# A change to a kernel

A Trainium2 kernel in raw Bass. Each change is traced through the code before it is run; then its result is given, and at the end why.

## The inputs

From the reference program:

~~~python
D_MODEL = 1024
BATCH = 1
SEQ = 128
DEPTH = 2
DEC_BATCH = 1
DEC_SEQ = 256
PAST_LEN = 128
GRID_W = 64
EPS = 1e-6
CONV_CH = 512
CONV_WIDTH = 31
N_Q_HEADS = 8
N_KV_HEADS = 2
Q_PER_KV = N_Q_HEADS // N_KV_HEADS
HEAD_DIM = 128
Q_BLOCK = 128
ROPE_THETA = 10000.0
ATTN_WIDTH = N_Q_HEADS * HEAD_DIM
KV_WIDTH = N_KV_HEADS * HEAD_DIM
IN0_WIDTH = 2 * CONV_CH + ATTN_WIDTH + 2 * KV_WIDTH
OUT0_WIDTH = CONV_CH + ATTN_WIDTH
SPLIT0 = [CONV_CH, 2 * CONV_CH, 2 * CONV_CH + ATTN_WIDTH, 2 * CONV_CH + ATTN_WIDTH + KV_WIDTH]
RET_HEADS = 8
RET_DK = 128
RET_DV = 256
RET_CHUNK = 128
RET_QK_WIDTH = RET_HEADS * RET_DK
RET_V_WIDTH = RET_HEADS * RET_DV
IN1_WIDTH = 2 * RET_QK_WIDTH + 3 * RET_V_WIDTH
SPLIT1 = [RET_QK_WIDTH, 2 * RET_QK_WIDTH, 2 * RET_QK_WIDTH + RET_V_WIDTH, 2 * RET_QK_WIDTH + 2 * RET_V_WIDTH]
N_GROUPS = 4
EXPERTS_PER_GROUP = 4
N_EXPERTS = N_GROUPS * EXPERTS_PER_GROUP
EXPERT_FF = 512
TOP_K = 2
~~~

The reference program's inputs, by name, type and shape:

~~~text
x_prompt: float32 [1, 128, 1024]
x_sample: float32 [1, 256, 1024]
cache_k0: float32 [1, 2, 128, 128]
cache_v0: float32 [1, 2, 128, 128]
state_ret_fwd1: float32 [1, 8, 128, 256]
state_ret_bwd1: float32 [1, 8, 128, 256]
c: float32 [1, 1024]
c_ctx: float32 [1024]
norm_mix_g0: float32 [1024]
mod_w0: float32 [1024, 6144]
mod_b0: float32 [6144]
in_w0: float32 [1024, 2560]
conv_w0: float32 [31, 512]
conv_b0: float32 [512]
conv_norm_g0: float32 [512]
conv_norm_b0: float32 [512]
q_norm_g0: float32 [128]
k_norm_g0: float32 [128]
out_w0: float32 [1536, 1024]
norm_ffn_g0: float32 [1024]
moe_grp_w0: float32 [1024, 4]
moe_grp_b0: float32 [4]
moe_rtr_w0: float32 [4, 1024, 4]
moe_rtr_b0: float32 [4, 4]
moe_w_gate0: float32 [16, 1024, 512]
moe_w_up0: float32 [16, 1024, 512]
moe_w_down0: float32 [16, 512, 1024]
norm_mix_g1: float32 [1024]
mod_w1: float32 [1024, 6144]
mod_b1: float32 [6144]
in_w1: float32 [1024, 8192]
ret_decay_fwd1: float32 [8]
ret_decay_bwd1: float32 [8]
out_w1: float32 [2048, 1024]
norm_ffn_g1: float32 [1024]
moe_grp_w1: float32 [1024, 4]
moe_grp_b1: float32 [4]
moe_rtr_w1: float32 [4, 1024, 4]
moe_rtr_b1: float32 [4, 4]
moe_w_gate1: float32 [16, 1024, 512]
moe_w_up1: float32 [16, 1024, 512]
moe_w_down1: float32 [16, 512, 1024]
final_norm_g: float32 [1024]
~~~

## The kernel

This version passes the check below. Parts that the changes do not touch are left out, as marked.

~~~python
from contextlib import ExitStack
import numpy as np
import concourse.bass as bass
from concourse import mybir
F32 = mybir.dt.float32
I32 = mybir.dt.int32
U32 = mybir.dt.uint32
ALU = mybir.AluOpType
ACT = mybir.ActivationFunctionType
AX = mybir.AxisListType.X
P = 128
D = 1024
KD = D // P
TT = 3
NT = TT * P
# ... lines 16 to 34 left out
PAIRS = NE // 2
FF = 512
CAP = 64
OVC = CAP // 2
OVS = (NT - CAP) // OVC
MORE = 10
DIRECT = PAIRS - 2
BY_ROWS = (4, 5)
UROWS = 2 * OVC
# ... lines 44 to 48 left out
C_ONE, C_IOTA, C_UPPER = 142, 270, 334
# ... lines 50 to 102 left out
HALF = 256
# ... lines 104 to 112 left out
def plan_stream():
# ... lines 114 to 117 left out
    use = [("mod", 0, c) for c in range(MODS)] + [("in", 0, 0), ("in", 0, 1)]
# ... lines 119 to 121 left out
    first = sorted(set(use), key=use.index)
    done = {key: max(n for n, k in enumerate(use) if k == key) for key in first}
    held = [None] * 5
    for key in first:
# ... lines 126 to 134 left out
    for n, (kind, layer, c) in enumerate(seen):
# ... lines 136 to 138 left out
INDEX = {key: i for i, key in enumerate(STREAM)}
# ... lines 140 to 147 left out
        JOBS[(1, _s, _t)] = len(JOBS) + 1
JOBS0 = 2 * CB + 3 * TT
MOD_COLS = (5, 0)
FIRST_MOD, FIRST_COLS = 6, 0
def mod_bank(g):
    return 6 + g % 2 if g < 4 else 1 + g % 2
FIRST_BANKS = ((1, 2, 3), (7, 4, 5))
# ... lines 155 to 163 stand in the diff
    if s in NORM_BANKS:
        return NORM_BANKS[s][t] + half
    if s == 0:
        return FIRST_BANKS[half][t]
    return SECOND_BANKS[t][half]
def sel_count(l, p):
    return sum(BY_ROWS[:l]) + p + 1
# ... lines 171 to 177 left out
def unit_counts(l, p):
    n, d = OVS * (PAIRS * l + p), OVS * (2 * l + max(p - DIRECT, 0))
    return [n * STEPS[0][i] + d * (STEPS[1][i] - STEPS[0][i]) for i in range(3)] + [n - d, (OVS + 1) * (PAIRS * l + p)]
PLAIN = ("q0",)
STEPS1 = [st for kind, st, t in RET if kind == "job" and t == 0 and st not in PLAIN]
PAIR_NO = {st: n for n, st in enumerate(STEPS1)}
# ... lines 184 to 192 left out
UNTIL = {e: n for n, e in enumerate(SHARED)}
COPIED = [e for e in JOB_EVENTS if e[2] == 0 or e[1] in PLAIN or (e[1][0] in "fb" and e[2] == 2)]
COPY_NO = {e: n + 1 for n, e in enumerate(COPIED)}
OUT_NO = {e: n + 1 for n, e in enumerate(OUT_EVENTS)}
ROPE_NO = {e: n + 1 for n, e in enumerate(ROPES)}
ROPED = {e: sum(r in RET[:RET.index(e)] for r in ROPES) for e in OUT_EVENTS}
LAST_JOB = JOBS[(1,) + JOB_EVENTS[-1][1:]]
def backbone_kernel(nc, x_in, cst, par, fgain, cache_k, cache_v, st_in, mod_w, in_w, out_w, w_gate,
                    w_up, w_down, y_out, new_k, new_v, st_out):
    with ExitStack() as ctx:
# ... lines 203 to 206 left out
        PS = ctx.enter_context(nc.psum_tensor("PS", [P, 8, 512], F32))
# ... lines 208 to 210 left out
        gate_row = sb("gate_row", [P, 2, D])
        C = sb("C", [P, C_ALL])
# ... lines 213 to 223 left out
        ident, ones = C[:, C_ID:C_ID + P], C[:, C_ONE:C_ONE + P]
        eps = C[:, C_EPS:C_EPS + 1]
        iota_cap = C[:, C_IOTA:C_IOTA + CAP]
# ... lines 227 to 231 left out
        def cutter(*areas):
            left = [[a, 0, n] for a, n in areas]
            def take(*shape):
# ... lines 235 to 241 left out
                return v.rearrange(f"p ({' '.join(names)}) -> p {' '.join(names)}", **dict(zip(names, shape)))
            return take
        hd = [nc.dram_tensor(f"hd{l}", [NT, D], F32).ap() for l in range(2)]
        yd = nc.dram_tensor("yd", [YROWS + OVS * UROWS, D], F32).ap()
# ... lines 246 to 248 left out
        h, G, hid, hidT = m(TT, D), m(2, D), m(FF), m(4, P)
        sel, sel_ov = m(TT, P), m(TT, P)
# ... lines 251 to 254 left out
        wl, wl2, there = m(TT, 4), m(TT, 4), m(2, TT)
        xn = h
        parts = ysb[:, 0:NT].rearrange("p (a b) -> p a b", a=TT)
        diag_f = G.rearrange("p a b -> p (a b)").rearrange("p (c k j) -> p c k j", c=2, k=KD)
        hc = cutter((hT.rearrange("p a b -> p (a b)"), KD * NT))
        gT, gT_ov, y_ov = hc(KD, P), hc(KD, P), hc(D)
# ... lines 261 to 267 stand in the diff
        y1, y2 = ([[back[l][:, c, :], back[l][:, 2 + c, :], G[:, c, :]] for l in range(2)] for c in range(2))
        fg = slot(MOE_SLOTS[1][0])[:, 0:D]
        a0 = cutter((area, AREA))
        apad, cv, tmp2 = a0(CB, APAD), a0(CB, CVN), a0(2, HQK, HD)
        modrow, qk = a0(2, 512), a0(TT, HQK, HD)
        vv = a0(4, KH, HD)
        kT = a0(KH, 4, P)
        kc = a0(KH, HD)
        qT, ctap = a0(QH, NT), a0(2, CVN)
        oT = slot(5)[:, 0:QH * NT].rearrange("p (a b) -> p a b", a=QH)
        diag_0 = slot(5)[:, 0:2 * D].rearrange("p (c k j) -> p c k j", c=2, k=KD)
# ... lines 279 to 282 left out
        sig = tm[:, 0:CB * NT].rearrange("p (a b) -> p a b", a=CB)
        pr = tm[:, 0:3 * NT].rearrange("p (a b) -> p a b", a=3)
        prT = tm[:, 3 * NT:5 * NT].rearrange("p (a b) -> p a b", a=2)
        z = qk.rearrange("p a b c -> p (a b c)")[:, 0:TT * CONV].rearrange("p (a b) -> p a b", a=TT)
        aT = apad.rearrange("p a b -> p (a b)")[:, 0:CB * NT].rearrange("p (a b) -> p a b", a=CB)
        s45 = cutter((ring[:, 4 * SLOT:6 * SLOT], 2 * SLOT))
        sg1, v1 = [s45(2, TT, 512)], [s45(TT, 512)]
        k1T, q1T = s45(4, NT), s45(4, NT)
# ... lines 291 to 301 left out
        mixT, mix, stout, rtmp = a1(4, NT), a1(TT, DV), a1(2, DV), a1(2, 512)
# ... lines 303 to 310 left out
        sumsq, rms, xn_ready, xnT_mm, hT_dve, hT_act, x_ready = map(sem, (
            "sumsq", "rms", "xn_ready", "xnT_mm", "hT_dve", "hT_act", "x_ready"))
        diag_ready, gate_mm, gate_copied, proj_mm, out_slot, out_mm, out_add = map(sem, (
# ... lines 314 to 323 left out
        sel_ready, idx_mm, idx_ready, h_stored, gath_mm, gath_copied, egate_mm, eup_mm, silu_done, hid_ready = map(sem, (
            "sel_ready", "idx_mm", "idx_ready", "h_stored", "gath_mm", "gath_copied", "egate_mm", "eup_mm", "silu_done",
            "hid_ready"))
        hidT_mm, hidT_copied, down_mm, y_copied, pair_stored, rows_ready, y1_scaled = map(sem, (
# ... lines 328 to 335 left out
        yd_filled, combined, selw_ready, selT_mm, selT_copied, y_gated, scat_mm, x_added = map(sem, (
# ... lines 337 to 341 left out
        ov_pe, ov_act, ov_dve, ov_key, ov_stored = map(sem, ("ov_pe", "ov_act", "ov_dve", "ov_key", "ov_stored"))
        ov_picks = sem("ov_picks")
# ... lines 344 to 361 left out
        def cnd(t):
            return 0 if t == 0 else 1
# ... lines 364 to 384 left out
        def _(sp):
# ... lines 386 to 416 left out
            for i, (kind, l, c) in enumerate(STREAM):
# ... lines 418 to 435 left out
                else:
                    if c == 0:
                        sp.wait_ge(x_ready, TT * (2 * l + 1))
# ... lines 439 to 453 left out
        def _(pe):
# ... lines 455 to 553 left out
            for b in range(CB):
                glu_part(0, b, range(4, KD)).then_inc(proj_mm, 1)
# ... lines 556 to 558 left out
            for n in range(3 * TT):
# ... lines 560 to 573 left out
                if n == 8:
                    pe.wait_ge(gate_copied, 2)
# ... lines 576 to 592 left out
            pe.wait_ge(gate_copied, 4)
# ... lines 594 to 665 left out
            def experts(l):
# ... lines 667 to 714 left out
                def up(j, p, half_mm):
                    W = [[], []]
                    for half in range(2):
                        w = here(6 * p + 2 * j + half)
                        if j == 0:
                            pe.wait_ge(gath_copied, 2 * (base + p) + half + 1)
# ... lines 721 to 726 left out
                        W = [W[e] + w[e] for e in range(2)]
                    return mm, W
                def hid_turn():
                    for i in range(4):
                        mm = pe.transpose(PS[:, 4, i * P:(i + 1) * P], hid[:, i * P:(i + 1) * P], ident)
                    return mm
                def down(p):
                    W = [[], []]
                    for part in range(2):
# ... lines 736 to 746 left out
                        W = [W[e] + w[e] for e in range(2)]
                    return W
# ... lines 749 to 752 left out
                            mm = pe.matmul(PS[:, 2 + half, i * P:(i + 1) * P], h[:, t, k * P:(k + 1) * P],
                                           pick[:, t, :], start=t == 0, stop=t == TT - 1)
                    return mm
                def turn_picks(pick):
                    for t in range(TT):
                        mm = pe.transpose(PS[:, 7, t * P:(t + 1) * P], pick[:, t, :], ident)
# ... lines 759 to 772 stand in the diff
                    for k in range(4):
                        for half in range(2):
                            for e in range(2):
                                o = 64 * half + OVC * e
# ... lines 777 to 792 stand in the diff
                        pe.wait_ge(ov_dve, c + 1)
                        turn_picks(sel_ov).then_inc(ov_pe, 1)
                    pe.wait_ge(ov_dve, c + (1 if p < DIRECT else 2))
# ... lines 796 to 813 stand in the diff
                    da, db, dc = STEPS[direct]
                    d = 2 * l + p - DIRECT
                    if p == 2:
                        pe.wait_ge(gate_copied, 4 * s + 4)
                    mm, W = up(0, p, gate_half)
                    mm.then_inc(egate_mm, 1)
                    mm, w = up(1, p, up_half)
                    mm.then_inc(eup_mm, 1)
                    W += w
                    next_tokens(p, 0)
                    if direct:
                        need(pe, x_added, 6 * d)
                        need(pe, ov_dve, c)
# ... lines 827 to 830 left out
                    n = pe.value_load(counts[0:1, p:p + 1], min_val=0, max_val=NT)
# ... lines 832 to 835 left out
                        token_rows(p + 3)
                    if p == 1:
                        gate_rows(s, (0, 1, 2, 3), [0])
                        pe.wait_ge(gath_copied, 2 * g + 4)
                        gate_rows(s, (0, 1, 2, 3), [1])
                    pe.wait_ge(hidT_copied, g + 1)
# ... lines 842 to 848 stand in the diff
                        for n6 in range(2 * TT):
                            if n6 < 3 or n6 == 4:
# ... lines 851 to 870 stand in the diff
                                    pe.nop()
                            pe.nop()
                    pe.nop()
                pe.wait_ge(sel_ready, sel_count(l, 0))
                gather(0, sel).then_inc(gath_mm, 1)
                pe.wait_ge(counts_ready, l + 1)
# ... lines 877 to 899 left out
            def product(n, j, lhs, rhs):
                for k in range(4):
                    mm = pe.matmul(PS[:, n % 3, j * HALF:(j + 1) * HALF], lhs(k), rhs(k), start=k == 0, stop=k == 3)
                return mm
            for ev in RET:
# ... lines 905 to 908 left out
                if kind == "job" and ev not in UNTIL:
                    w, m = wslot(INDEX[("in", 1, a)]), PAIR_NO[a]
                    first, second, third = (UNTIL[("prod", a, i)] for i in range(3))
                    if b == 1:
                        bank_free(first)
                        product(first, 0, lambda k: hT[:, k, cols(1)], lambda k: w[:, k, 0:HALF])
                        product(first, 1, lambda k: hT[:, 4 + k, cols(1)], lambda k: w[:, 4 + k, 0:HALF]).then_inc(prod_mm, 1)
# ... lines 916 to 921 left out
                        product(first, 0, lambda k: hsum[:, 2, k, :], lambda k: term[:, 2, k, :]).then_inc(proj_mm, 1)
                    else:
                        pe.wait_ge(term_ready, 4 * m + 4)
                        product(second, 1, lambda k: hT[:, 4 + k, cols(2)], lambda k: term[:, 3, k, :]).then_inc(prod_mm, 1)
# ... lines 926 to 929 left out
                elif kind == "job":
                    i = INDEX[("in", 1, a)]
                    arrived(pe, i)
                    if a == "q0":
                        if b == 1:
                            turn_tile(2, 2)
                        elif b == 0:
                            pe.wait_ge(x_ready, 2 * TT)
# ... lines 938 to 951 left out
                elif kind == "turn":
                    if a == 0:
                        pe.wait_ge(gate_copied, 12)
# ... lines 955 to 1009 left out
        def _(act):
            def first_copy(h):
                act.wait_ge(mod_mm, 2 * h + 2)
                act.activation(modrow[:, 1 - h, :], PS[:, FIRST_MOD, :], ACT.Copy).then_inc(mod_copied, 1)
            def mod_copies(l, chunks):
                for c in chunks:
                    if c % MODS == MODS - 1:
# ... lines 1017 to 1019 left out
                        act.activation(modrow[:, g % 2, :], PS[:, mod_bank(g), :], ACT.Copy).then_inc(mod_copied, 1)
            def preload(func):
                act.activation(stat[:, 62:63], eps, func)
            def norm_stats(s, t):
# ... lines 1024 to 1027 left out
                else:
                    act.wait_ge(x_ready, TT * (s - 1) + t + 1)
# ... lines 1030 to 1032 left out
            def last_stats(s):
# ... lines 1034 to 1038 left out
                act.wait_ge(x_ready, TT * s)
# ... lines 1040 to 1073 left out
            def gate_copies(s, banks, rows=range(4)):
                for i in rows:
                    act.wait_ge(gate_mm, 4 * s + i + 1)
                    act.activation(gate_row[:, i // 2, (i % 2) * 512:(i % 2) * 512 + 512],
                                   PS[:, banks[i % len(banks)], :], ACT.Copy).then_inc(gate_copied, 1)
            act.sem_inc(ov_stored, 16)
# ... lines 1080 to 1091 left out
            for b in range(CB):
                act.wait_ge(proj_mm, JOBS[(0, 1, b)])
                act.activation(sig[:, b, :], PS[:, GLU_BANK[1][b], 0:NT], ACT.Sigmoid).then_inc(sig_done, 1)
# ... lines 1095 to 1137 left out
            for u in range(TT * QH + 3):
# ... lines 1139 to 1146 left out
                if 2 <= u < TT * QH + 2:
# ... lines 1148 to 1150 left out
                    act.activation(prT[:, w % 2, 0:n], PS[:, 5 + w % 2, 0:n], ACT.Copy).then_inc(prT_copied, 1)
                if u >= 3 and (u - 3) % 4 == 3:
                    g = (u - 3) // 4
                    act.wait_ge(o_mm, g + 1)
                    act.activation(oT[:, 4 * (g % 2):4 * (g % 2) + 4, cols(g // 2)],
                                   PS[:, 7, :].rearrange("p (a b) -> p a b", a=4),
                                   ACT.Copy).then_inc(o_copied, 1)
# ... lines 1158 to 1167 left out
            def experts(l):
# ... lines 1169 to 1171 left out
                act.activation(parts.rearrange("p a b -> p (a b)"), PS[:, 3, 0:NT], ACT.Copy).then_inc(router_copied, 1)
                for i in range(6):
                    act.wait_ge(hback_mm, 6 * l + i + 1)
                    act.activation(h[:, i // 2, (i % 2) * 512:(i % 2) * 512 + 512], PS[:, BACK_TO_H[s][i // 2] + i % 2, :],
                                   ACT.Copy).then_inc(h_copied, 1)
# ... lines 1177 to 1181 left out
                def copy2(dst, bank):
                    for half in range(2):
                        a = act.activation(dst[:, half * 512:half * 512 + 512], PS[:, bank + half, :], ACT.Copy)
                    return a
                def gathered(p, half):
                    act.wait_ge(gath_mm, 2 * (base + p) + half + 1)
                    act.activation(gT[:, 4 * half:4 * half + 4, :].rearrange("p a b -> p (a b)"), PS[:, 2 + half, :],
                                   ACT.Copy).then_inc(gath_copied, 1)
                def store(src, at, landed):
# ... lines 1191 to 1218 stand in the diff
                    act.activation(y1[l][t], y1[l][t], ACT.Identity, scale=there[:, 0, t:t + 1]).then_inc(y1_scaled, 1)
                def pair(p):
                    g, direct = base + p, p >= DIRECT
                    a, b, c, o, _ = unit_counts(l, p)
                    da, db, dc = STEPS[direct]
                    d = 2 * l + p - DIRECT
                    n = act.value_load(counts[0:1, p:p + 1], min_val=0, max_val=NT)
# ... lines 1226 to 1228 left out
                    with act.If(n < CAP + 1):
                        act.wait_ge(gate_half, g + 1)
                        act.sem_inc(expert_free[0], 1)
                        act.wait_ge(egate_mm, g + 1)
                        act.sem_inc(expert_free[0], 1)
                        act.activation(sgate, PS[:, 0, :], ACT.Silu).then_inc(silu_done, 1)
                        act.wait_ge(up_half, g + 1)
                        act.sem_inc(expert_free[1], 1)
                        act.wait_ge(eup_mm, g + 1)
                        act.sem_inc(expert_free[1], 1)
# ... lines 1239 to 1243 left out
                    if direct:
                        act.wait_ge(selT_mm, d + 1)
                        act.activation(selT.rearrange("p a b -> p (a b)"), PS[:, 7, 0:NT], ACT.Copy).then_inc(selT_copied, 1)
                    act.wait_ge(hidT_mm, g + 1)
                    act.activation(hidT.rearrange("p a b -> p (a b)"), PS[:, 4, :], ACT.Copy).then_inc(hidT_copied, 1)
# ... lines 1249 to 1257 left out
                    else:
                        need(act, pair_stored, 16 * (DIRECT * l + p))
                        for half in range(2):
                            act.wait_ge(down_mm, 2 * g + half + 1)
                            act.activation(ysb[:, half * 512:half * 512 + 512], PS[:, 5 + half, :],
                                           ACT.Copy).then_inc(y_copied, 1)
                        act.wait_ge(y_copied, 2 * (DIRECT * l + p) + 2)
# ... lines 1265 to 1267 left out
                        act.wait_ge(ov_stored, 32 * o + 16)
                        store(ysb, at, pair_stored)
                    with act.If(n > CAP):
                        unit(p, a, b, at + P, 32 * o + 16, n, CAP + OVC + 1)
                        with act.If(n < CAP + OVC + 1):
                            act.wait_ge(ov_act, b + db)
                            act.sem_inc(ov_act, db * (OVS - 1))
                            if not direct:
                                act.sem_inc(ov_pe, da * (OVS - 1))
                                act.wait_ge(ov_stored, 32 * o + 48)
                                act.sem_inc(ov_stored, 32 * (OVS - 1))
                        with act.Else():
                            with act.Fori(1, OVS) as u:
# ... lines 1281 to 1283 left out
                                with act.Else():
                                    act.wait_ge(ov_act, u * db + b)
                                    act.sem_inc(ov_act, db)
                                    if not direct:
                                        act.wait_ge(ov_stored, u * 32 + 32 * o + 16)
                                        act.sem_inc(ov_stored, 32)
                                act.nop()
                        act.sem_inc(expert_free[2], 2)
                    with act.Else():
                        need(act, ov_act, b)
                        act.sem_inc(ov_act, db * OVS)
                        if not direct:
                            act.wait_ge(ov_stored, 32 * o + 16)
                            act.sem_inc(ov_stored, 32 * OVS)
# ... lines 1298 to 1308 left out
            def copy_products(a):
# ... lines 1310 to 1320 left out
                act.activation(products, PS[:, UNTIL[("prod", a, 0)] % 3, :], ACT.Copy).then_inc(prod_copied, 1)
                act.wait_ge(proj_mm, JOBS[(1, a, 1)])
                act.activation(target(a)[:, 1024 + HALF:1536], PS[:, UNTIL[("prod", a, 0)] % 3, 0:HALF],
                               ACT.Copy).then_inc(prod_copied, 1)
# ... lines 1325 to 1340 left out
            for ev in RET:
# ... lines 1342 to 1348 left out
                elif kind == "job" and ev in COPY_NO:
                    act.wait_ge(proj_mm, JOBS[(1, a, b)])
                    bank, part = UNTIL[ev] % 3, int(a[1])
                    if a == "f1" and b == 0:
                        act.wait_ge(gate_mm, 12)
                    if a[0] == "q":
                        need(act, mix_ready, 4 * part)
                        if part == 0:
                            act.wait_ge(gate_copied, 8)
# ... lines 1358 to 1365 left out
                    act.activation(dst[:, b, :], PS[:, bank, :],
                                   ACT.Silu if a[0] in "fb" else ACT.Copy).then_inc(job_copied, 1)
                elif kind == "gate":
                    gate_copies(2, [3, 4, 5, 6])
                elif kind == "turn":
                    for t in range(TT):
                        for j, dst in enumerate((q1T, k1T)):
                            act.wait_ge(turn_mm, 6 * a + 2 * t + j + 1)
                            act.activation(dst[:, :, cols(t)], PS[:, 3 + j, :].rearrange("p (a b) -> p a b", a=4),
                                           ACT.Copy, scale=DK ** -0.5 if j else 1.0).then_inc(turn_copied, 1)
                elif kind == "A":
                    act.wait_ge(rA_mm, 3 * a + 2)
                    need(act, state_out, 32 * a)
                    act.activation(stout.rearrange("p a b -> p (a b)"), PS[:, 4, :], ACT.Copy).then_inc(stout_ready, 1)
# ... lines 1380 to 1394 left out
                elif kind == "C":
# ... lines 1396 to 1404 left out
                    act.activation(mixT[:, o:o + 2, cols(2)], PS[:, 7, 0:2 * P].rearrange("p (a b) -> p a b", a=2),
                                   ACT.Copy).then_inc(mixT_copied, 1)
# ... lines 1407 to 1415 left out
        def _(pool):
# ... lines 1417 to 1430 left out
            def experts(l):
# ... lines 1432 to 1436 left out
                pool.wait_ge(gate_copied, 8 * l + 8)
# ... lines 1438 to 1445 left out
                pool.wait_ge(pair_stored, 16 * DIRECT * (l + 1))
                pool.wait_ge(ov_stored, 32 * OVS * DIRECT * (l + 1) + 16)
                pool.wait_ge(expert_free[2], 2 * (base + DIRECT))
# ... lines 1449 to 1454 left out
            for i in range(MORE):
                pool.dma_start(yd[(DIRECT + i) * P:(DIRECT + i + 1) * P, :], C[:, 0:D]).then_inc(yd_filled, 16)
# ... lines 1457 to 1475 left out
        def _(dve):
# ... lines 1477 to 1572 left out
            last = [None] * 3
            def conv_tap(b, j):
# ... lines 1575 to 1578 left out
                else:
                    dve.wait_ge(dve_chain, last[b])
# ... lines 1581 to 1660 left out
            dve.wait_ge(gate_copied, 4)
            for i in range(6):
# ... lines 1663 to 1669 left out
                if half:
                    i.then_inc(x_ready, 1)
# ... lines 1672 to 1677 left out
            def experts(l):
# ... lines 1679 to 1729 left out
                def more_picks(p, count, step):
                    keys = key[:, :, 2 * p:2 * p + 2]
                    dve.tensor_scalar(keys, keys, -float(step), None, ALU.add).then_inc(ov_key, 1)
                    dve.wait_ge(ov_key, count)
                    dve.tensor_tensor(sel_ov[:, :, 0:UROWS].rearrange("p t (e c) -> p t e c", e=2),
                                      keys.unsqueeze(3).to_broadcast([P, TT, 2, OVC]),
                                      iota_cap[:, 0:OVC].unsqueeze(1).unsqueeze(1).to_broadcast([P, TT, 2, OVC]),
                                      ALU.is_equal).then_inc(ov_picks, 1)
# ... lines 1738 to 1761 left out
                link(dve.tensor_tensor(over, key48.unsqueeze(2).to_broadcast([P, TT * NE, OVS]),
                                       steps.unsqueeze(1).to_broadcast([P, TT * NE, OVS]), ALU.is_gt))
                land = C[:, C_LAND:C_LAND + 2 * OVS].rearrange("p (e u) -> p e u", e=2)
                over2 = over.rearrange("p (a e) u -> p a e u", e=2)
                link(dve.tensor_tensor(over2, over2, land.unsqueeze(1).to_broadcast([P, TT * PAIRS, 2, OVS]), ALU.mult))
# ... lines 1767 to 1774 left out
                kept = 2 * DIRECT
# ... lines 1776 to 1786 left out
                def back_to_x(t):
# ... lines 1788 to 1790 left out
                    link(dve.tensor_tensor(y1[l][t], y1[l][t], gate_row[:, cnd(t), :], ALU.mult))
                    dve.tensor_tensor(x[:, t, :], x[:, t, :], y1[l][t], ALU.add).then_inc(combined, 1)
                    dve.wait_ge(combined, TT * l + t + 1)
                def gated():
                    for half in range(2):
                        for c in range(2):
                            yield half, c, dve.tensor_tensor(ygate[c][:, half * 512:half * 512 + 512], PS[:, 5 + half, :],
                                                             gate_row[:, c, half * 512:half * 512 + 512], ALU.mult)
# ... lines 1799 to 1805 stand in the diff
                    d = 2 * l + p - DIRECT
                    da, db, dc = STEPS[direct]
                    n = dve.value_load(counts[0:1, p:p + 1], min_val=0, max_val=NT)
                    if BY_ROWS[l] <= p + 3 < PAIRS:
                        picks(p + 3, sel_ov).then_inc(early_ready, 1)
                    if p + 1 <= DIRECT:
# ... lines 1812 to 1814 left out
                        elif p + 1 == DIRECT:
                            link(picks(p + 1, sel))
                            weighted(p + 1, sel).then_inc(selw_ready, 1)
                    elif last:
# ... lines 1819 to 1824 left out
                        dve.wait_ge(expert_free[0], 2 * base + 1)
                        gate_diag(s)
                    dve.wait_ge(silu_done, g + 1)
                    dve.wait_ge(eup_mm, g + 1)
                    dve.tensor_tensor(hid, sgate, PS[:, 1, :], ALU.mult).then_inc(hid_ready, 1)
                    if last:
# ... lines 1831 to 1841 stand in the diff
                            if half == 0 and k == 1:
                                dve.wait_ge(down_mm, 2 * g + 2)
                    def unit(a, b, c):
# ... lines 1845 to 1889 stand in the diff
                                    dve.sem_inc(ov_dve, dc)
                                    dve.wait_ge(ov_picks, u + e + 1)
# ... lines 1892 to 1901 stand in the diff
                        dve.sem_inc(expert_free[2], 1)
                        if direct:
                            for n6 in range(2 * TT):
                                dve.wait_ge(scat_mm, 6 * d + n6 + 1)
                                add(p, n6).then_inc(x_added, 1)
                                if last and BACK[n6][1]:
                                    dve.wait_ge(x_added, 6 * d + n6 + 1)
                                    dve.sem_inc(x_ready, 1)
                        need(dve, ov_dve, c)
                        dve.sem_inc(ov_dve, dc * OVS)
                        need(dve, ov_picks, e)
                        dve.sem_inc(ov_picks, OVS + 1)
                        need(dve, ov_key, e)
                        dve.sem_inc(ov_key, OVS + 1)
                    if direct and not last:
                        dve.wait_ge(x_added, 6 * d + 6)
# ... lines 1918 to 1943 left out
            def pair_sums(a, b):
# ... lines 1945 to 1959 left out
                middle, last = dst[:, 512 + HALF:1024 + HALF], dst[:, 1024 + HALF:1536]
# ... lines 1961 to 1965 left out
                second, third = (PS[:, UNTIL[("prod", a, i)] % 3, :] for i in (1, 2))
                dve.wait_ge(prod_copied, 2 * m + 2)
                dve.tensor_tensor(last, last, products[:, 0:HALF], ALU.add).then_inc(sums_done, 1)
                dve.wait_ge(prod_mm, 2 * m + 2)
                dve.wait_ge(sums_done, 6 * m + 2)
                dve.tensor_tensor(middle.rearrange("p (a b) -> p a b", a=2), last.unsqueeze(1).to_broadcast([P, 2, HALF]),
                                  second.rearrange("p (a b) -> p a b", a=2), ALU.add).then_inc(sums_done, 1)
                dve.wait_ge(proj_mm, JOBS[(1, a, 2)])
                dve.wait_ge(sums_done, 6 * m + 3)
                dve.tensor_tensor(last, last, third[:, 0:HALF], ALU.add).then_inc(sums_done, 1)
                dve.tensor_tensor(middle, middle, third, ALU.add).then_inc(sums_done, 1)
                dve.wait_ge(sums_done, 6 * m + 4)
                dve.tensor_tensor(last, last, third[:, HALF:], ALU.add).then_inc(sums_done, 1)
# ... lines 1979 to 1984 left out
            for ev in order:
# ... lines 1986 to 1995 left out
                elif kind == "out":
# ... lines 1997 to 1999 left out
                    if OUT_NO[ev] == 1:
                        dve.wait_ge(gate_copied, 12)
# ... lines 2002 to 2006 left out
                    if a == 3 and half:
                        i.then_inc(x_ready, 1)
                        dve.wait_ge(x_ready, 6 + t + 1)
# ... lines 2010 to 2130 left out
        return nc.dram_tensor(name, shape, _mybir.dt.from_np(_np.dtype("float32")), kind="ExternalOutput").ap()
# ... lines 2132 to 2159 left out
~~~

## The check

Each version is built for the chip and then run in the instruction-level simulator with its race detector on. The run must end, and the outputs must be finite and agree with the reference within bounds. A version can fail by a data race, a semaphore race, a deadlock, NaN or inf, wrong values, a read of memory that it has not written, or a refusal by the build. The simulator fills memory that was never written with NaN and refuses most reads of bytes that still belong to an earlier tile.

## Change 1, to the kernel above

~~~diff
--- before.py
+++ after.py
@@ -155,9 +155,9 @@
 GLU_BANK = ((6, 1, 2, 3), (0, 4, 5, 7))
 SECOND_BANKS = ((5, 6), (3, 4), (7, 5))
 BACK = ((0, 0), (1, 0), (0, 1), (2, 0), (1, 1), (2, 1))
-BACK_BANK = ((2, 3, 4, 7, 5, 6), (2, 3, 4, 7, 0, 1))
-FEW_BACK = ((1, 2), (2, 6), (0, 4))
-STEPS = ((5, 4, 1), (9, 4, 5))
+BACK_BANK = (2, 3, 4, 7, 5, 6)
+FEW_BACK = (((1, 2), (2, 6), (0, 4)), ((0, 4), (1, 2), (2, 6)))
+STEPS = ((6, 5, 1), (10, 5, 7))
 NORM_BANKS = {1: (6, 0, 2), 3: (6, 4, 2)}
 BACK_TO_H = {1: (4, 6, 0), 3: (0, 4, 6)}
 def turn_bank(s, t, half):
@@ -261,7 +261,8 @@
         over = y_ov[:, 0:TT * NE * OVS].rearrange("p (a b) -> p a b", b=OVS)
         more = y_ov[:, 512:512 + PAIRS * OVS].rearrange("p (a b) -> p a b", b=OVS)
         tri = y_ov[:, 640:640 + PAIRS * PAIRS].rearrange("p (a b) -> p a b", b=PAIRS)
-        gT_few = gT_ov.rearrange("p a b -> p (a b)")[:, NT:NT + KD * UROWS].rearrange("p (a b) -> p a b", a=KD)
+        gT_few = gT_ov.rearrange("p a b -> p (a b)")[:, NT:NT + KD * UROWS].rearrange("p (i h b) -> p h i b", i=4, h=2)
+        few_row = gT_ov.rearrange("p a b -> p (a b)")[:, NT:NT + KD * UROWS]
         selT = gT_ov.rearrange("p a b -> p (a b)")[:, 0:NT].rearrange("p (a b) -> p a b", a=TT)
         ygate = [ysb, y_ov]
         back = [slot(MOE_SLOTS[l][LANDING % NSLOT]).rearrange("p (a b) -> p a b", a=4) for l in range(2)]
@@ -759,14 +760,14 @@
                     return mm
                 def scatter(p, n):
                     t, half = BACK[n]
-                    return pe.matmul(PS[:, BACK_BANK[p - DIRECT][n], :], selT[:, t, :],
+                    return pe.matmul(PS[:, BACK_BANK[n], :], selT[:, t, :],
                                      ygate[cnd(t)][:, half * 512:half * 512 + 512], start=True, stop=True)
                 def up_few(j, W):
                     for k in range(KD):
                         for half in range(2):
                             for e in range(2):
                                 o = 64 * half + OVC * e
-                                mm = pe.matmul(PS[o:o + OVC, j, 0:HALF], gT_few[:, k, OVC * e:OVC * e + OVC],
+                                mm = pe.matmul(PS[o:o + OVC, j, 0:HALF], gT_few[:, k // 4, k % 4, OVC * e:OVC * e + OVC],
                                                W[e][k][:, half * HALF:half * HALF + HALF], start=k == 0, stop=k == KD - 1)
                     return mm
                 def down_few(W):
@@ -777,16 +778,19 @@
                                 mm = pe.matmul(PS[o:o + OVC, 5, :], hidT[:, k % 2, 64 * (k // 2) + OVC * e:64 * (k // 2) + OVC * e + OVC],
                                                W[e][k][:, half * 512:half * 512 + 512], start=k == 0, stop=k == 3)
                     return mm
-                def unit(p, a, b, c, e, W):
+                def gather_few(e):
                     pe.wait_ge(ov_picks, e + 1)
-                    for k in range(KD):
-                        for t in range(TT):
-                            mm = pe.matmul(PS[:, 2, k * UROWS:(k + 1) * UROWS], h[:, t, k * P:(k + 1) * P],
-                                           sel_ov[:, t, 0:UROWS], start=t == 0, stop=t == TT - 1)
+                    for t in range(TT):
+                        for half in range(2):
+                            mm = pe.matmul(PS[64 * half:64 * half + UROWS, 0, :], sel_ov[:, t, 0:UROWS],
+                                           h[:, t, half * 512:half * 512 + 512], start=t == 0, stop=t == TT - 1)
                     mm.then_inc(ov_pe, 1)
+                def unit(p, a, b, c, W):
                     pe.wait_ge(ov_act, b + 1)
-                    if p >= DIRECT:
-                        pe.wait_ge(x_added, 6 * (2 * l + p - DIRECT) + 6)
+                    for i in range(4):
+                        mm = pe.transpose(PS[:, 1, i * P:(i + 1) * P], hid[:, i * P:(i + 1) * P], ident)
+                    mm.then_inc(ov_pe, 1)
+                    pe.wait_ge(ov_act, b + 2)
                     up_few(0, W[0:2]).then_inc(ov_pe, 1)
                     up_few(1, W[2:4]).then_inc(ov_pe, 1)
                     if p >= DIRECT:
@@ -796,18 +800,20 @@
                     for i in range(2):
                         mm = pe.transpose(PS[:, 4, i * P:(i + 1) * P], hid[:, i * P:(i + 1) * P], ident)
                     mm.then_inc(ov_pe, 1)
-                    pe.wait_ge(ov_act, b + 3)
+                    pe.wait_ge(ov_act, b + 4)
                     down_few(W[4:6]).then_inc(ov_pe, 1)
                     if p >= DIRECT:
-                        for t, bank in FEW_BACK:
-                            pe.wait_ge(ov_dve, c + (3 if t else 4))
+                        first, second = [group for group in ([0], [1, 2])][::1 if p == PAIRS - 1 else -1]
+                        place = dict(FEW_BACK[p == PAIRS - 1])
+                        for n, group in enumerate((first, second)):
                             for half in range(2):
+                                pe.wait_ge(ov_dve, c + 3 + 2 * n + half)
                                 q = slice(64 * half, 64 * half + UROWS)
-                                mm = pe.matmul(PS[:, bank + half, :], selT[q, t, :], ygate[cnd(t)][q, 0:512],
-                                               start=True, stop=True)
-                            if t:
-                                mm.then_inc(ov_pe, 1)
-                        mm.then_inc(ov_pe, 1)
+                                for t in group:
+                                    mm = pe.matmul(PS[:, place[t] + half, :], selT[q, t, :], ygate[cnd(t)][q, 0:512],
+                                                   start=True, stop=True)
+                                    if half:
+                                        mm.then_inc(ov_pe, 1)
                 def pair(p):
                     g, direct = base + p, p >= DIRECT
                     a, b, c, _, e = unit_counts(l, p)
@@ -842,7 +848,7 @@
                     need(pe, y_copied, 2 * (DIRECT * l + min(p, DIRECT)))
                     need(pe, ov_act, b)
                     W += down(p)
-                    if direct:
+                    def scatters():
                         pe.wait_ge(selT_copied, d + 1)
                         if p == DIRECT:
                             pe.wait_ge(gath_copied, 2 * g + 4)
@@ -851,20 +857,21 @@
                                 pe.wait_ge(y_gated, 4 * d + (1, 2, 3, 0, 4)[n6])
                             scatter(p, n6).then_inc(scat_mm, 1)
                     with pe.If(n < CAP + 1):
+                        if direct:
+                            scatters()
                         need(pe, ov_pe, a)
                         pe.sem_inc(ov_pe, da * OVS)
                     with pe.Else():
-                        if p + 1 < PAIRS:
-                            pe.wait_ge(gath_copied, 2 * g + 4)
+                        gather_few(e)
                         if direct:
-                            pe.wait_ge(x_added, 6 * d + 2)
-                        else:
-                            pe.wait_ge(y_copied, 2 * (DIRECT * l + p) + 2)
+                            scatters()
                         with pe.Fori(0, 2) as v:
                             with pe.If(n > v * OVC + CAP):
                                 with pe.Fori(0, v * (OVS - 2) + 1) as u:
                                     with pe.If(n > v * OVC + u * OVC + CAP):
-                                        unit(p, v * da + u * da + a, v * db + u * db + b, v * dc + u * dc + c, v + u + e, W)
+                                        unit(p, v * da + u * da + a, v * db + u * db + b, v * dc + u * dc + c, W)
+                                        with pe.If(n > v * OVC + u * OVC + CAP + OVC):
+                                            gather_few(v + u + e + 1)
                                     with pe.Else():
                                         pe.wait_ge(ov_pe, v * da + u * da + a)
                                         pe.sem_inc(ov_pe, da)
@@ -1191,28 +1198,30 @@
                     act.dma_start(yd[bass.ds(at, P), :], src).then_inc(landed, 16)
                 def unit(p, a, b, at, stored, n, bound):
                     act.wait_ge(ov_pe, a + 1)
-                    act.activation(gT_few.rearrange("p a b -> p (a b)"), PS[:, 2, :], ACT.Copy).then_inc(ov_act, 1)
+                    act.activation(hid, PS[:, 0, :], ACT.Copy).then_inc(ov_act, 1)
                     act.wait_ge(ov_pe, a + 2)
+                    act.activation(few_row, PS[:, 1, :], ACT.Copy).then_inc(ov_act, 1)
+                    act.wait_ge(ov_pe, a + 3)
                     act.activation(sgate[:, 0:HALF], PS[:, 0, 0:HALF], ACT.Silu).then_inc(ov_act, 1)
                     with act.If(n < bound):
                         act.sem_inc(expert_free[0], 2)
-                        act.wait_ge(ov_pe, a + 3)
+                        act.wait_ge(ov_pe, a + 4)
                         act.sem_inc(expert_free[1], 2)
-                    act.wait_ge(ov_pe, a + 4)
+                    act.wait_ge(ov_pe, a + 5)
                     if p >= DIRECT:
                         act.activation(selT.rearrange("p a b -> p (a b)"), PS[:, 7, 0:NT], ACT.Copy)
-                        act.wait_ge(ov_pe, a + 5)
+                        act.wait_ge(ov_pe, a + 6)
                     act.activation(hidT[:, 0:2, :].rearrange("p a b -> p (a b)"), PS[:, 4, 0:HALF], ACT.Copy).then_inc(ov_act, 1)
                     if p < DIRECT:
-                        act.wait_ge(ov_pe, a + 5)
+                        act.wait_ge(ov_pe, a + 6)
                         act.wait_ge(ov_stored, stored)
                         act.activation(y_ov[:, 0:512], PS[:, 5, :], ACT.Copy).then_inc(ov_act, 1)
-                        act.wait_ge(ov_act, b + 4)
+                        act.wait_ge(ov_act, b + 5)
                         for half in range(2):
                             act.dma_start(yd[bass.ds(at, UROWS), half * 512:half * 512 + 512],
                                           y_ov[64 * half:64 * half + UROWS, 0:512]).then_inc(ov_stored, 16)
                     else:
-                        act.wait_ge(ov_pe, a + 6)
+                        act.wait_ge(ov_pe, a + 7)
                         act.sem_inc(ov_act, 1)
                 def scale_back(t):
                     act.wait_ge(y1_back[t], 16 * (l + 1))
@@ -1799,7 +1808,7 @@
                 def add(p, n):
                     t, half = BACK[n]
                     c = slice(half * 512, half * 512 + 512)
-                    return dve.tensor_tensor(x[:, t, c], x[:, t, c], PS[:, BACK_BANK[p - DIRECT][n], :], ALU.add)
+                    return dve.tensor_tensor(x[:, t, c], x[:, t, c], PS[:, BACK_BANK[n], :], ALU.add)
                 def pair(p):
                     g, direct, last = base + p, p >= DIRECT, p == PAIRS - 1
                     a, b, c, _, e = unit_counts(l, p)
@@ -1831,11 +1840,11 @@
                         back_to_x(2)
                     if BY_ROWS[l] <= p + 3 < PAIRS:
                         token_rows(p + 3)
-                    if p == DIRECT:
-                        dve.wait_ge(gate_copied, 4 * s + 4)
-                        dve.wait_ge(pair_stored, 16 * DIRECT * (l + 1))
-                        dve.wait_ge(ov_stored, 32 * OVS * DIRECT * (l + 1) + 16)
-                    if direct:
+                    def gate_result():
+                        if p == DIRECT:
+                            dve.wait_ge(gate_copied, 4 * s + 4)
+                            dve.wait_ge(pair_stored, 16 * DIRECT * (l + 1))
+                            dve.wait_ge(ov_stored, 32 * OVS * DIRECT * (l + 1) + 16)
                         dve.wait_ge(down_mm, 2 * g + 1)
                         for half, k, i in gated():
                             i.then_inc(y_gated, 1)
@@ -1845,45 +1854,57 @@
                         if direct:
                             dve.wait_ge(ov_pe, a + 1)
                             weighted_few(p).then_inc(ov_dve, 1)
-                        dve.wait_ge(ov_act, b + 2)
-                        dve.wait_ge(ov_pe, a + 3)
+                        dve.wait_ge(ov_act, b + 3)
+                        dve.wait_ge(ov_pe, a + 4)
                         dve.tensor_tensor(hid[:, 0:HALF], sgate[:, 0:HALF], PS[:, 1, 0:HALF], ALU.mult).then_inc(ov_dve, 1)
                         if direct:
-                            dve.wait_ge(ov_pe, a + 6)
-                            for k in (1, 0):
+                            dve.wait_ge(ov_pe, a + 7)
+                            for k in ((0, 1) if last else (1, 0)):
                                 for half in range(2):
                                     q = slice(64 * half, 64 * half + UROWS)
-                                    i = dve.tensor_tensor(ygate[k][q, 0:512], PS[q, 5, :],
-                                                          gate_row[q, k, half * 512:half * 512 + 512], ALU.mult)
-                                i.then_inc(ov_dve, 1)
-                            for n3, (t, bank) in enumerate(FEW_BACK):
-                                dve.wait_ge(ov_pe, a + 7 + n3)
-                                i = dve.tensor_tensor(x[:, t, :], x[:, t, :],
-                                                      PS[:, bank:bank + 2, :].rearrange("p a b -> p (a b)"), ALU.add)
+                                    dve.tensor_tensor(ygate[k][q, 0:512], PS[q, 5, :],
+                                                      gate_row[q, k, half * 512:half * 512 + 512], ALU.mult).then_inc(ov_dve, 1)
+                    def unit_to_x(a, c, ready):
+                        for n3, (t, bank) in enumerate(FEW_BACK[last]):
+                            dve.wait_ge(ov_pe, a + 8 + n3)
+                            i = dve.tensor_tensor(x[:, t, :], x[:, t, :],
+                                                  PS[:, bank:bank + 2, :].rearrange("p a b -> p (a b)"), ALU.add)
+                            if ready:
+                                i.then_inc(x_ready, 1)
+                                dve.wait_ge(x_ready, TT * (2 * l + 1) + n3 + 1)
+                        if ready:
+                            dve.sem_inc(ov_dve, 1)
+                        else:
                             i.then_inc(ov_dve, 1)
-                            dve.wait_ge(ov_dve, c + 5)
+                        dve.wait_ge(ov_dve, c + 7)
                     with dve.If(n > CAP):
                         need(dve, ov_pe, a)
                         more_picks(p, e + 1, CAP)
                         if direct:
+                            gate_result()
                             for n6 in range(2 * TT):
                                 dve.wait_ge(scat_mm, 6 * d + n6 + 1)
                                 add(p, n6).then_inc(x_added, 1)
                             dve.wait_ge(x_added, 6 * d + 6)
                         unit(a, b, c)
-                        more_picks(p, e + 2, OVC)
                         with dve.If(n < CAP + OVC + 1):
+                            if direct:
+                                unit_to_x(a, c, last)
                             dve.wait_ge(ov_dve, c + dc)
                             dve.sem_inc(ov_dve, dc * (OVS - 1))
                             if direct:
                                 dve.sem_inc(ov_pe, da * (OVS - 1))
-                            dve.wait_ge(ov_picks, e + 2)
-                            dve.sem_inc(ov_picks, OVS - 1)
-                            dve.sem_inc(ov_key, OVS - 1)
+                            dve.sem_inc(ov_picks, OVS)
+                            dve.sem_inc(ov_key, OVS)
                         with dve.Else():
+                            if direct:
+                                unit_to_x(a, c, False)
+                            more_picks(p, e + 2, OVC)
                             with dve.Fori(1, OVS) as u:
                                 with dve.If(n > u * OVC + CAP):
                                     unit(u * da + a, u * db + b, u * dc + c)
+                                    if direct:
+                                        unit_to_x(u * da + a, u * dc + c, False)
                                     more_picks(p, u + e + 2, OVC)
                                 with dve.Else():
                                     dve.wait_ge(ov_dve, u * dc + c)
@@ -1892,10 +1913,12 @@
                                     dve.sem_inc(ov_picks, 1)
                                     dve.sem_inc(ov_key, 1)
                                 dve.nop()
+                            if last:
+                                dve.sem_inc(x_ready, TT)
                         dve.nop()
-                        if last:
-                            dve.sem_inc(x_ready, TT)
                     with dve.Else():
+                        if direct:
+                            gate_result()
                         dve.wait_ge(down_half, g + 1)
                         dve.sem_inc(expert_free[2], 1)
                         dve.wait_ge(down_mm, 2 * g + 2)
~~~

### Trace

1. The hunks in order.
- Constants: BACK_BANK becomes one tuple (2,3,4,7,5,6). FEW_BACK becomes two orders, indexed by last pair. STEPS goes from (5,4,1),(9,4,5) to (6,5,1),(10,5,7).
- gT_few gets the view `p (i h b) -> p h i b`; few_row is its flat twin.
- PE: scatter, up_few, gather_few (banks 0, output row halves), unit (transposes of hid to bank 1), the few scatter, scatters(), and the If/Else order.
- ACT unit: copies bank 0 to hid and bank 1 to few_row; the counts shift by one.
- DVE: add, gate_result, unit, unit_to_x, the more_picks order, the x_ready increments.

2. PE's ov_pe count per unit. Plain: gather 1, transpose 2, up 3 and 4, hid transpose 5, down 6; da = 6. Direct: gather 1, transpose 2, up 3, up 4, turn_picks(sel_ov) 5, hid transpose 6, down 7, then one increment per t at half 1, so 8, 9, 10; da = 10. ACT waits a+1 (gather), a+2, a+3 (up 0), a+4 (up 1), a+5 (turn or hid transpose), a+6 (hid transpose when direct, down when plain), a+7 (down when direct). All agree.

3. ov_act per unit: hid copy 1, few_row 2, silu 3, hidT 4, and 5 from the y_ov copy or sem_inc; db = 5. PE waits b+1, b+2, b+4; DVE waits b+3 for silu; ACT waits b+5 before its DMA. All agree.

4. ov_dve. Plain: hid product 1; dc = 1. Direct: weighted_few 1, product 2, gated products 3, 4, 5, 6, unit_to_x 7; dc = 7. PE's few scatter waits c+3+2n+half: n=0 takes 3 and 4, n=1 takes 5 and 6. The unseen line before turn_picks is `pe.wait_ge(ov_dve, c + 1)`, and `c + (1 if p < DIRECT else 2)` follows. Both fit.

5. Gated order against groups. On the last pair DVE gates k = 0 then 1, and PE's slice [::1] gives [0] then [1,2]; cnd(0)=0, cnd(1)=cnd(2)=1. Otherwise k = 1, 0, and [::-1] gives [1,2] then [0]. FEW_BACK[last=1] = (0,4),(1,2),(2,6); FEW_BACK[0] = (1,2),(2,6),(0,4). For group [1,2], increments come at half 1 for t=1, then t=2, matching n3.

6. Banks of the few scatter: t=0 uses 4,5; t=1 uses 2,3; t=2 uses 6,7. Does t=0 overwrite bank 5 while DVE still reads down_few there? On the last pair, group 0 comes first: half 0 goes to bank 4 after c+3; half 1 goes to bank 5 after c+4. But DVE reads bank 5 again for k=1 (c+5, c+6) after that.
DVE's k=1 product reads `PS[q, 5, :]` on both row halves. PE's half 1 matmul for t=0 writes PS[:, place[0]+1 = 5] once ov_dve is at c+4, and k=1 is not yet read. Check against FEW_BACK index: `FEW_BACK[p == PAIRS - 1]` with True = index 1: ((0,4),(1,2),(2,6)), so place[0] = 4 and bank 5 is written.

7. Is place[0] + half really 5, and is down_few in bank 5? `mm = pe.matmul(PS[o:o + OVC, 5, :], ...)` is unchanged, and gated reads bank 5. In the old code t=0 waited for c+4, after both k, hence safe. In the new last-pair order PE waits only c+4, which is k=0's second half. Nothing in PE's stream between that wait and the matmul waits for c+5 or c+6; those come with n=1, after the matmul.

8. Does anything else order them? Within the loop, n=0, half=1: `pe.wait_ge(ov_dve, c + 4)`, then the matmul into bank 5 on all 128 partitions with start=True. DVE's next instructions are the two k=1 products on bank 5, with no wait on PE between them. So a TensorE write and a VectorE read touch the same bank and partitions unordered; the PSUM page of the Trainium skill states that this is a bank collision and not arbitrated. The data are also needed: k=1's operand would be destroyed for t=1 and t=2.
For the non-last direct pair, [1,2] goes first into banks 2,3,6,7, and t=0 half 0 into bank 4 after c+5, half 1 into bank 5 after c+6, when all gating is done. That one is ordered.

9. Does the last pair overflow in the drawn input, so that unit runs for it? CAP is 64 with NT = 384 tokens, top-2 of 16 experts, so a mean of 48 per expert; a count above 64 for one expert of the last pair in one of two layers is data-dependent. counts are not printed. The race detector follows what executes, so this bears on the forecast. The change tunes the overflow route carefully, including a special order for the last pair and an x_ready path, which suggests that the path is exercised.

10. hid reuse: ACT writes hid from bank 0 after gather_few. The main hid was read by hid_turn on PE, earlier on PE than gather_few, whose ov_pe increment ACT awaits; matmuls complete in program order. Bank 0 in gather_few was read by ACT's silu of the main gate; DVE's hid waited silu_done and PE's hid_turn waited hid_ready, so bank 0 is free of that read, and bank 1 likewise of DVE's hid product through hid_ready. Closed for these reads.
The next unit's gather_few writes bank 0 after ACT's silu b+3 (PE passed b+4). The hid copy by ACT follows hidT's transposes on PE. Closed.

11. few_row occupies columns NT to NT+512 of gT_ov, with KD*UROWS = 512: columns 64(2i+h)+b. The transpose of hid block i puts row 64·half+b at column i·128+64·half+b, so `gT_few[:, k//4, k%4]` selects feature 512·half+128·i. Correct.

12. Picks: gather_few(e) waits e+1; more_picks(e+2) on DVE now follows unit. It writes sel_ov after turn_picks and after gather_few, both awaited through ov_pe a+7. In the single-unit branch e totals 1+OVS through sem_inc(OVS). Closed.

13. DVE's gate_result in the overflow path: y_gated, then scatters wait y_gated; gather_few precedes scatters on PE and needs ov_picks from more_picks, which is issued first. No cycle. selT's second write by ACT waits a+5, after scatters on PE. Closed.

14. x_ready in the last pair: three increments when n < 97 with sem_inc(ov_dve,1), otherwise sem_inc(TT). Counts agree. scatters write banks 2,3,4,7,5,6; bank 5 and 6 entries wait y_gated 4d+4. Order of the tuple at n6=3 has no wait, with bank 7, which selT's copy has read. Closed.

15. Ranking: the last pair's t=0, half=1 matmul into bank 5, beside DVE's k=1 gating reads of bank 5, is the one fault found. It is met whenever the last pair has more than CAP tokens for an expert; then it is a race on every schedule, since no wait exists. If no drawn count triggers it, the version passes. The forecast is a data race.

Verdict before the run: it fails with a data race (chance of passing: 21 in 100).

### Result

The version failed with a data race.

~~~text
PsumBankConflict: PSUM bank conflict (core 0): PE WRITE(PS) and the earlier DVE READ(PS) both use PSUM bank 5, partitions 0-31, and nothing orders them: the earlier instruction is DVE instruction #456 and engine PE is only synchronized with DVE instructions through #455.
Prior Instruction I-12730 : DVE TensorTensor out=[dt.float32@hT_set+2048:[[3072, 64], [1, 512]]] in=[dt.float32@PS_set+2560:[[4096, 64], [1, 512]], dt.float32@gate_row_set+1024:[[2048, 64], [1, 512]]] op=AluOpType.mult  update:S[ov_dve]++1
Current Instruction I-3575 :  PE Matmult wait:S[ov_dve]>=R[PE_tmp_3572] out=[dt.float32@PS_set+2560:[[4096, 128], [1, 512]]] in=[dt.float32@area_set+1104384:[[17256, 64], [1, 512]], dt.float32@hT_set+197632:[[3072, 64], [1, 128]]] start_tensor_calc=True stop_tensor_calc=True tile_size=(64, 128) tile_position=(64, 0)  update:S[ov_pe]++1
~~~

## Trying a fix

Steps 6 to 8 found it: PE I-3575, `tile_position=(64, 0)`, is the t=0, half=1 matmul, and DVE #456, I-12730, is the k=1, half=0 product still reading bank 5. On the last pair t=0 needs banks other than 4 and 5; 0 and 1 are already drained.

~~~diff
--- before.py
+++ after.py
@@ -157,5 +157,5 @@
 BACK = ((0, 0), (1, 0), (0, 1), (2, 0), (1, 1), (2, 1))
 BACK_BANK = (2, 3, 4, 7, 5, 6)
-FEW_BACK = (((1, 2), (2, 6), (0, 4)), ((0, 4), (1, 2), (2, 6)))
+FEW_BACK = (((1, 2), (2, 6), (0, 4)), ((0, 0), (1, 2), (2, 6)))
 STEPS = ((6, 5, 1), (10, 5, 7))
 NORM_BANKS = {1: (6, 0, 2), 3: (6, 4, 2)}
~~~

Before the few scatter PE has waited for ov_act b+4, past the silu of bank 0, and for ov_dve c+3, past the product that reads bank 1. A further gather_few waits for picks made after unit_to_x. Counts are unchanged, and both sides take the banks from FEW_BACK. The remaining risk is left-out code after the last pair, or a fault that this message hid in the early x_ready increments. Chance of passing: 70 in 100.

The patched version passed the check.

The run confirms that moving the last pair's t=0 off bank 5 removes the conflict, and the check found no second fault behind it. The patch cures the fault: it adds no wait and gives up none of the change; the other order needs no mending, since there t=0 goes last. The cause's "banks other than 4 and 5" is too wide: only bank 5 was still being read. The patched version was not run on a chip.

## Why change 1 failed

The rule is the one on the PSUM page of the Trainium skill: two engines that touch one bank and quadrant must be ordered. The earlier kernel also put t=0 in banks 4 and 5, but last, after `c + 4`, when one increment per k meant that both k were read. On a chip a colliding read mostly returns wrong data, and an early write would also destroy the k=1 input (not run).

The trace in hindsight. The forecast was right. Steps 6 to 8 decided it.

Step 4 calls `pe.wait_ge(ov_dve, c + 1)` an "unseen line"; it is printed, just before `turn_picks(sel_ov)`.

Step 12 says the sel_ov reads are "both awaited through ov_pe a+7". That holds for direct pairs; in a plain pair DVE's unit waits only to a+4, which still covers the gather at a+1.

Step 10 rested on a hid_ready wait in left-out lines, and step 9 guessed that the overflow path is exercised. The message settles the latter: the last pair's few-token matmul ran. The patched version then passed, which agrees with the steps that found the rest in order.

To carry over. When a change reorders a consumer's per-group waits so that a PSUM write starts after only part of another engine's reads, check that no bank and quadrant written that early is one those remaining reads still use.
